# A change to a kernel

A Trainium2 kernel in raw Bass. Each change is traced through the code before it is run; then its result is given, and at the end why.

## The inputs

From the reference program:

~~~python
D_MODEL = 1024
BATCH = 1
SEQ = 256
DEPTH = 1
HEAD_DIM = 64
DA_HEADS = 4
DA_QK = DA_HEADS * 2 * HEAD_DIM
DA_V = DA_HEADS * 2 * HEAD_DIM
NA_HEADS = 8
NA_W = NA_HEADS * HEAD_DIM
GRID_W = 64
NA_ROWS = 8
NA_COLS = 16
Q_BLOCK = 128
D_FF = int(math.ceil(8 * D_MODEL / 3 / 256) * 256)
IN_COLS = 2 * DA_QK + DA_V + 3 * NA_W + 2 * D_MODEL
EPS = 1e-6
NEG = -1e30
MLA_HEADS = 8
MLA_NOPE_DIM = 64
MLA_ROPE_DIM = 32
MLA_QK_DIM = MLA_NOPE_DIM + MLA_ROPE_DIM
MLA_V_DIM = 64
MLA_WIDTH = MLA_HEADS * MLA_V_DIM
MLA_Q_RANK = 384
MLA_KV_RANK = 256
ROPE_THETA = 10000.0
GLA_HEADS = 4
GLA_DV = D_MODEL // 2
GLA_DK = GLA_DV // 2
GLA_HEAD_K = GLA_DK // GLA_HEADS
GLA_HEAD_V = GLA_DV // GLA_HEADS
GLA_GATE_RANK = 16
GLA_GATE_TAU = 16.0
GLA_CHUNK = 64
D_FF_2 = -(-8 * D_MODEL // (3 * 256)) * 256
NORM_EPS = 1e-6
IN_SIZES = (MLA_Q_RANK, MLA_KV_RANK, MLA_ROPE_DIM,
            GLA_DK, GLA_DK, GLA_DV, GLA_GATE_RANK, GLA_DV,
            D_MODEL, D_MODEL)
def setup_inputs(seed=0):
    out = dict(first_inputs(seed))
    for name, value in second_inputs(seed + 1).items():
        if name != "x":
            out[name + "_2"] = value
    return out
def setup_inputs(seed=0):
    import zlib
    import numpy as np
    out = dict(_drawn_inputs(seed))
    spreads = {}
    factors = {'subln_w': 3.056,
     'rpb': 2.714,
     'post_mix_w': 2.982,
     'pre_ffn_w': 3.124,
     'post_ffn_w': 4.538,
     'ln_mix_2': 6.456,
     'mla_norm_cq_2': 8.0,
     'mla_norm_ckv_2': 8.0,
     'gla_b_gate_2': 6.942,
     'gla_norm_2': 8.0,
     'ln_ffn_2': 16.566,
     'final_norm_2': 8.075}
    for name, (base, spread) in spreads.items():
        noise = np.random.default_rng([zlib.crc32(name.encode()), seed]).standard_normal(out[name].shape)
        drawn = base * np.exp(spread * noise) if base else spread * noise
        out[name] = __import__('jax').numpy.asarray(drawn.astype(out[name].dtype))
    for name, factor in factors.items():
        out[name] = (out[name] * factor).astype(out[name].dtype)
    return out
~~~

## The kernel

This version passes the check below. Parts that the changes do not touch are left out, as marked.

~~~python
import math
from contextlib import ExitStack
import concourse.bass as bass
# ... lines 4 to 9 stand in the diff
ACT = mybir.ActivationFunctionType
AX = mybir.AxisListType
P = 128
SEQ = 256
TOKS = SEQ // P
D = 1024
KD = D // P
D_FF = 2816
KF = D_FF // P
EPS = 1e-6
# ... lines 20 to 22 left out
GRID, NA_ROWS, NA_COLS = 64, 8, 16
RPB_ROW, RPB_HEAD = 2 * NA_COLS - 1, (2 * NA_ROWS - 1) * (2 * NA_COLS - 1)
MLA_H, NOPE, ROPE, MLA_QK, MLA_V = 8, 64, 32, 96, 64
# ... lines 26 to 31 stand in the diff
    ("qk_a", ("w_in",), KD, ((0, 0, 512, 0), (0, 512, 512, 512))),
# ... lines 33 to 54 left out
    ("up25", ("ffn_w_gate_2", "ffn_w_up_2"), KD, ((0, 2560, 256, 0), (1, 2560, 256, 256))),
# ... lines 56 to 61 stand in the diff
    UNITS += [(_s[0], kt) for kt in range(_s[2])]
def timeline(last=None):
    out = []
    def do(*step):
        return ("do",) + step
# ... lines 67 to 79 left out
    def whole(name, t, inside=None, behind=6):
# ... lines 81 to 87 stand in the diff
        whole(f"{up}0", 1, do("ffn_turn", f"{up}0", 0), 4)
# ... lines 89 to 100 left out
        for t in range(TOKS):
            for kt in range(tail, KF):
                out.append(("mm", down, t, kt))
                if nxt and (t, kt) == (1, KF - 2):
                    out.append(do("norm_turn", nxt, 0))
# ... lines 106 to 116 stand in the diff
    q[0].append(do("q_b_turn", 0))
# ... lines 118 to 190 left out
def program(nc, known, last, ins, out):
# ... lines 192 to 194 left out
    with ctx:
        def tick(name, key=None, by=1):
            if name not in sems:
                sems[name] = ctx.enter_context(nc.semaphore(name))
            counts[name] = counts.get(name, 0) + by
            marks[name, key] = counts[name]
            return sems[name], by
        def at(name, key=None):
            if name not in sems:
                sems[name] = ctx.enter_context(nc.semaphore(name))
            return sems[name], known.get((name, key), 1) if known else 1
        def last_of(name):
            return sems[name], counts[name]
        def sb(name, shape, dtype=F32, scope=ctx):
            return scope.enter_context(nc.sbuf_tensor(name, shape, dtype))
        hi = sb("weights_high", [P, RING, 1024], F32R)
        with ExitStack() as s:
            raw = sb("weights_raw", [P, RING, 1024], F32, s)
        lo = sb("weights_low", [P, RING, 1024], F32R)
# ... lines 214 to 220 stand in the diff
        lam = sb("lambda", [P, 4])
# ... lines 222 to 230 left out
        after = sb("sum_after", [P, P])
        lmask = sb("level_mask", [P, 7, GLA_CHUNK])
        def sb1(name, shape, dtype=F32):
            return sb(name, shape, dtype, att1)
        with ExitStack() as att1:
# ... lines 236 to 242 left out
            PT1 = sb1("probs_T_1", [P, 2, 512])
# ... lines 244 to 250 stand in the diff
        with ExitStack() as s:
# ... lines 252 to 275 left out
        with ExitStack() as s:
# ... lines 277 to 282 left out
            vm = sb("v_latent", [P, TOKS, 512], F32, s)
# ... lines 284 to 292 stand in the diff
        aux = [ctx.enter_context(nc.psum_tensor(f"aux{i}", [P, 512], F32)) for i in range(4)]
        def acc_of(t):
            return acc[:, 2 * t:2 * t + 2, :]
        free_col = [0]
        cols = {}
        def stat(key, n=1):
            if key not in cols:
                cols[key] = free_col[0]
                free_col[0] += n
                assert free_col[0] <= 256
            return stats[:, cols[key]:cols[key] + n]
        def operand(name, kt):
# ... lines 305 to 314 left out
            return hT, kt
# ... lines 316 to 321 stand in the diff
            if st[0] == "mm" and st[2] == TOKS - 1:
# ... lines 323 to 350 left out
        def _(sp):
# ... lines 352 to 354 left out
            def bc(ap, n=P):
                return ap.to_broadcast([n, ap.shape[-1]]) if ap.shape[0] == 1 else ap
            def load_small(dst, src, key):
                sp.dma_start(dst, src).then_inc(*tick("small_loaded", key, 16))
            def weights(u):
                name, kt = UNITS[u]
                slot = u % RING
                if u >= RING:
                    sp.wait_ge(*at(*slot_free(u - RING)))
                for m, c, w, d in SC[name][3]:
# ... lines 365 to 379 stand in the diff
            flat = gates1.rearrange("p g t d -> p (g t d)")
# ... lines 381 to 388 left out
            for u in range(RING, n_units):
                weights(u)
                if u == FIRST["gate_b"] + 4:
                    sp.wait_ge(*at("scored", ("da", 7)))
                    for t in range(TOKS):
                        sp.dma_start(x[:, t, :], dram["x"][0, t * P:(t + 1) * P, :])\
# ... lines 395 to 404 stand in the diff
                    sp.wait_ge(*at("pool", "bias_masked"))
                    for g in range(2):
# ... lines 407 to 412 stand in the diff
                    src = x[:, t, :]
                else:
                    sp.wait_ge(*at("normed", ("final", t)))
                    src = row[:, t, :]
                sp.dma_start(out[0, t * P:(t + 1) * P, :], src).then_inc(*tick("stored", t, 16))
            sp.wait_ge(*at("stored", TOKS - 1))
        @block.scalar
        def _(act):
            split = [0]
            def advance(n):
# ... lines 423 to 430 stand in the diff
                act.wait_ge(*at("turned", key))
                nc.scalar.activation(dst[0][:, kt0:kt0 + n, t * P:(t + 1) * P],
                                     aux[bank][:, 0:n * P].rearrange("p (k s) -> p k s", k=n), ACT.Copy,
                                     scale=scale).then_inc(*tick("turned_high", key))
            def sum_squares(src, junk, key):
                nc.scalar.activation(junk, src, ACT.Square, accum_out=stat(("ss", key))).then_inc(
# ... lines 437 to 498 stand in the diff
                    for n in range(2):
# ... lines 500 to 503 left out
                elif kind == "norm_turn":
                    tag, t = a
# ... lines 506 to 519 stand in the diff
# ... lines 520 to 618 left out
                elif kind == "gla_output":
                    t, = a
                    act.wait_ge(*at("gla_done", ("out", t)))
                    nc.scalar.activation(ob2[:, t, :], aux[t][:, :], ACT.Square).then_inc(*tick("act", ("gla_sq", t)))
                elif kind == "mla_turn":
                    t, = a
                    for b in range(4):
                        act.wait_ge(*at("turned", ("mla", t, b)))
                        dst = (qmT, kmT)[b // 2]
# ... lines 628 to 633 stand in the diff
# ... lines 634 to 640 left out
        def _(pe):
# ... lines 642 to 650 left out
            def turn(key, bank, tiles, read):
                into(bank)
                for n, src in enumerate(tiles):
                    w = src.shape[-1]
                    i = nc.tensor.transpose(aux[bank][0:w, n * P:(n + 1) * P], src, ident[:, :])
                i.then_inc(*tick("turned", key))
                reader[bank] = read
            def slices(ap, n):
                return [ap[:, k * P:(k + 1) * P] for k in range(n)]
# ... lines 660 to 690 left out
# ... lines 691 to 700 stand in the diff
                    pe.wait_ge(*at("acc_act", ("qk_a", t)))
                    for b, r in ((0, ("vec", ("q_a", t))), (1, ("turned_out", ("k_a", t)))):
                        turn(("qk_a", t, b), 2 * t + b, slices(row[:, t, 512 * b:512 * b + 512], 4), r)
                elif kind in ("q_b_turn", "k_b_turn"):
                    t, = a
                    pe.wait_ge(*at("acc_act", ("v_a_q_b" if kind == "q_b_turn" else "k_b_v_b", t)))
# ... lines 707 to 862 left out
                elif kind == "mla_turn":
# ... lines 864 to 866 left out
                    pe.wait_ge(*at("acc_act", ("ukv", t)))
                    for b in range(4):
                        src = (row[:, t, 0:768].rearrange("p (h d) -> p h d", h=MLA_H), ktm[:, t, :, :])[b // 2]
# ... lines 870 to 877 stand in the diff
        @block.vector
        def _(dve):
            split = [0]
            def advance(n):
# ... lines 882 to 891 stand in the diff
                dve.wait_ge(*last_of("vec_chain"))
            def signal(i, name, key, wait=False):
                i.then_inc(*tick(name, key))
                if wait:
                    dve.wait_ge(*last_of(name))
            def turned_low(key, bank, n, dst, kt0, t, scale=1.0):
                dve.wait_ge(*at("turned_high", key))
                s = slice(t * P, (t + 1) * P)
                nc.vector.scalar_tensor_tensor(dst[1][:, kt0:kt0 + n, s],
# ... lines 901 to 911 stand in the diff
                a0, a1 = acc[:, 2 * t, :], acc[:, 2 * t + 1, :]
# ... lines 913 to 927 stand in the diff
                    dve.wait_ge(*at(*(("act", ("gate", "gate_a", t)) if name == "branch_a" else
# ... lines 929 to 931 left out
                elif name in ("branch_b", "mla_o"):
                    g = gates1[:, 1, t, :] if name == "branch_b" else ga2[:, t, :]
                    dve.wait_ge(*at(*(("act", ("gate", "gate_b", t)) if name == "branch_b" else
                                      ("acc_act", ("gate_a2", t)))))
                    signal(nc.vector.scalar_tensor_tensor(two(g), two(g), 1.0, acc_of(t), ALU.add, ALU.mult),
                           "acc_vec", (name, t), True)
# ... lines 938 to 952 stand in the diff
                elif name.startswith("up"):
                    w = SC[name][3][0][2]
# ... lines 955 to 972 stand in the diff
                    then(nc.vector.tensor_tensor(r[:, 1, 1, :], kr[:, t, 0, :], sin[:, t, :], ALU.mult))
                    then(nc.vector.tensor_tensor(kr[:, t, 0, :], r[:, 0, 0, :], r[:, 1, 0, :], ALU.subtract))
                    then(nc.vector.tensor_tensor(kr[:, t, 1, :], r[:, 0, 1, :], r[:, 1, 1, :], ALU.add))
                elif name == "gla_og":
# ... lines 977 to 984 stand in the diff
# ... lines 985 to 993 left out
                    signal(nc.vector.tensor_tensor(q[:, :, 16:32], A[:, :, 16:32], B[:, :, 16:32], ALU.add),
# ... lines 995 to 1013 stand in the diff
# ... lines 1014 to 1016 left out
                elif kind == "qk_a_turn":
                    t, = a
                    dve.wait_ge(*at("turned", ("qk_a", t, 0)))
# ... lines 1020 to 1065 left out
                elif kind == "da_norm":
                    qt, = a
                    dve.wait_ge(*at("act", ("da_sq", qt)))
                    signal(nc.vector.tensor_reduce(stat(("ss", ("da", qt)), 4),
                                                   ob1.rearrange("p (h d) -> p h d", h=4), AX.X, ALU.add),
                           "sumsq_vec", ("da", qt))
                elif kind == "da_heads":
                    qt, = a
                    dve.wait_ge(*at("rstd", ("da", qt)))
# ... lines 1075 to 1083 stand in the diff
                    if kind == "na":
                        dve.wait_ge(*at("turned", ("y", "da", 1) if qt == 0 else ("y", "na", 0)))
# ... lines 1086 to 1162 left out
                elif kind == "gla_output":
                    t, = a
                    dve.wait_ge(*at("act", ("gla_sq", t)))
# ... lines 1166 to 1174 stand in the diff
                    m = nc.vector.memset(inv[:, i:i + 1], 1.0 / (10000.0 ** (i / 16)))
# ... lines 1176 to 1196 left out
                for n in range(2):
                    m = nc.vector.tensor_tensor_reduce(out=lam_in[:, 2 * n, :], in0=lam_in[:, 2 * n, :],
# ... lines 1199 to 1210 stand in the diff
                elif st[0] == "take":
# ... lines 1212 to 1217 left out
        def _(pool):
            g = nc.gpsimd
            def then(i):
                i.then_inc(*tick("pool_chain"))
                pool.wait_ge(*last_of("pool_chain"))
            def done(i, name, key):
                i.then_inc(*tick(name, key))
                pool.wait_ge(*last_of(name))
            def rstd(sem, key, n, width=1):
                pool.wait_ge(*at(sem, key))
# ... lines 1228 to 1250 stand in the diff
                    done(g.tensor_scalar(gz[:, :, :], gz[:, :, :], 1.0, 1.0, ALU.mult, ALU.add), "pool", "one_plus")
# ... lines 1252 to 1265 left out
                elif kind == "gla_state":
                    pool.wait_ge(*at("vec", ("level", len(LEVELS))))
                    for c in range(2):
                        s = slice(c * 64, c * 64 + 64)
                        for hb in range(2):
                            done(g.tensor_copy(AT[s, :, :, hb, c, :].rearrange("p t f i -> p (t f) i"), AC[s, hb, :, :]), "pool", "attn_blocks")
# ... lines 1272 to 1279 stand in the diff
            done(g.affine_select(out=ident[:, :], in_=ident[:, :], compare_op=ALU.not_equal, fill=1.0, base=0,
                            pattern=[[-1, P]], channel_multiplier=1), "pool", "ident")
            for t in range(TOKS):
# ... lines 1283 to 1289 stand in the diff
            pool.wait_ge(*at("bias_loaded", (1, NA_HEADS - 1)))
# ... lines 1291 to 1371 left out
~~~

## The check

Each version is built for the chip and then run in the instruction-level simulator with its race detector on. The run must end, and the outputs must be finite and agree with the reference within bounds. A version can fail by a data race, a semaphore race, a deadlock, NaN or inf, wrong values, a read of memory that it has not written, or a refusal by the build. The simulator fills memory that was never written with NaN and refuses most reads of bytes that still belong to an earlier tile. The race detector takes semaphore waits and drains, with what follows from them, as order. Queue order serves between TensorE's matmuls and transposes, except in the row-tile case below; on another engine it does not order a compute instruction's write after an earlier compute instruction's read, whatever the distance. It also counts as data races, when nothing orders them, two engines on one PSUM bank and 32-partition quadrant, reads included; two matmuls from different row tiles of one tiling mode into one bank and quadrant; and two Pool instructions in which different Q7 cores both read or both write the same 16 partitions, the cores being counted from each operand's start partition. A wait on an engine's compute instruction covers its earlier compute instructions. Most reads of SBUF or PSUM bytes last written under another tensor's name are refused, padding included.

## Change 1, to the kernel above

~~~diff
--- before.py
+++ after.py
@@ -4,6 +4,7 @@
 from concourse import mybir
 F32 = mybir.dt.float32
 F32R = mybir.dt.float32r
+BF16 = mybir.dt.bfloat16
 I32 = mybir.dt.int32
 U32 = mybir.dt.uint32
 ALU = mybir.AluOpType
@@ -26,6 +27,9 @@
 Q_RANK, KV_RANK = 384, 256
 GLA_H, GLA_DK, GLA_DV, GLA_CHUNK = 4, 64, 128, 64
 LEVELS = (32, 16, 8, 4, 2, 1)
+GAIN_COLS = {"pre_mix_w": (0, 8), "pre_ffn_w": (8, 8), "ln_mix_2": (16, 8), "ln_ffn_2": (24, 8),
+             "mla_norm_cq_2": (32, 3), "mla_norm_ckv_2": (35, 2), "subln_w": (37, 1), "gla_norm_2": (38, 1)}
+N_GAIN = 39
 RING = 9
 LAG = 3
 SUPER = [
@@ -56,6 +60,20 @@
     ("down2", ("ffn_w_down_2",), KF, ((0, 0, 512, 0), (0, 512, 512, 512))),
 ]
 SC = {s[0]: s for s in SUPER}
+def gain_col(name, kt):
+    if name == "branch_a":
+        return 37
+    if name == "gla_o":
+        return 38
+    if name in ("uq", "ukv"):
+        return (32 if name == "uq" else 35) + kt
+    if name in ("latent", "gla_qkv", "gla_og", "gate_a2", "gate_b2"):
+        return 16 + kt
+    if name in ("branch_b", "out", "down", "mla_o", "out2", "down2"):
+        return None
+    if name.startswith("up"):
+        return (24 if name.startswith("up2") and len(name) == 4 else 8) + kt
+    return kt
 FIRST, UNITS = {}, []
 for _s in SUPER:
     FIRST[_s[0]] = len(UNITS)
@@ -81,7 +99,7 @@
         for kt in range(SC[name][2]):
             out.append(("mm", name, t, kt))
             if inside and kt == behind:
-                out.append(inside)
+                out.extend(inside if isinstance(inside, list) else [inside])
         out.append(("take", name, t))
     def ffn(up, down, tag, nxt):
         whole(f"{up}0", 0, do("norm_turn", tag, 1), 6)
@@ -106,11 +124,9 @@
             if nxt and t == 1:
                 out.append(("ahead", FIRST[down] + KF + 5))
             out.append(("take", down, t))
-    out.append(do("first_norm", 0))
+    out.append(do("norm_turn", "mix", 0))
     out.append(("ahead", 1))
-    out.append(do("norm_turn", "mix", 0))
-    out.append(do("first_norm", 1))
-    whole("qk_a", 0, do("norm_turn", "mix", 1), 3)
+    whole("qk_a", 0, [do("norm_turn", "mix", 1), do("stats", "mix", 0), do("stats", "mix", 1)], 3)
     whole("qk_a", 1, do("setup"), 1)
     mm("v_a_q_b", 2, [[do("qk_a_turn", 0)], [do("qk_a_turn", 1)]], 1, 4)
     q = [[] for _ in range(24)]
@@ -214,7 +230,9 @@
         row = sb("row", [P, TOKS, D])
         hT = [sb("h_high", [P, KD, SEQ], F32R), sb("h_low", [P, KD, SEQ], F32R)]
         yT = [sb("y_high", [P, KD, SEQ], F32R), sb("y_low", [P, KD, SEQ], F32R)]
-        gain = sb("gain", [P, 2, D])
+        gain = sb("gain", [P, D])
+        gcol = sb("gain_columns", [P, N_GAIN])
+        grow = sb("gain_rows", [N_GAIN, P])
         ident = sb("ident", [P, P])
         stats = sb("stats", [P, 256])
         half = sb("minus_half", [P, 4])
@@ -244,7 +262,6 @@
             ob1 = sb1("heads_1", [P, 512])
             gates1 = sb1("gates_1", [P, 2, TOKS, D])
             lam_in = sb1("lambda_in", [P, 4, HD])
-            sub_w = sb1("subln_bc", [P, P])
             dist = sb1("distance", [P, TOKS, SEQ])
             nbias = sb1("minus_bias", [P, NA_HEADS, 6, GRID])
         x = sb("x", [P, TOKS, D])
@@ -284,9 +301,6 @@
             kr = sb("k_rope", [P, TOKS, 2, 16], F32, s)
             rt = sb("rope_tmp", [P, 2, MLA_H, 2, 16], F32, s)
             ob2 = sb("heads_2", [P, TOKS, 512], F32, s)
-            cq_w = sb("norm_cq_bc", [P, Q_RANK], F32, s)
-            ckv_w = sb("norm_ckv_bc", [P, KV_RANK], F32, s)
-            gln_w = sb("gla_norm_bc", [P, GLA_DV], F32, s)
             gb_w = sb("gla_bias_bc", [P, 256], F32, s)
             wg2 = sb("gla_gate2", [16, 256], F32, s)
         acc = ctx.enter_context(nc.psum_tensor("acc", [P, 4, 512], F32))
@@ -316,6 +330,7 @@
         OPERAND_READY = {"qk_a": "mix", "branch_a": "y_da", "branch_b": "y_na", "out": "merged", "up0": "ffn",
                          "latent": "mix2", "uq": "latent", "ukv": "latent", "gla_o": "y_gla", "mla_o": "y_mla",
                          "out2": "merged2", "up20": "ffn2"}
+        TURN_READY = {"ffn": ("residual", "out"), "mix2": ("residual", "down"), "ffn2": ("residual", "out2")}
         used_before, n_used = [], 0
         for st in steps:
             used_before.append(n_used)
@@ -365,15 +380,12 @@
                     src = dram[SC[name][1][m]][0, kt * P:(kt + 1) * P, c:c + w]
                     sp.dma_start(raw[:, slot, d:d + w], src).then_inc(*tick(f"raw_loaded{slot}", u, 16))
             load_x(0)
-            sp.dma_start(gain[:, 0, :], bc(dram["pre_mix_w"])).then_inc(*tick("gain0", "mix", 16))
             weights(0)
             load_x(1)
             for u in range(1, RING):
                 weights(u)
-            sp.dma_start(gain[:, 1, :], bc(dram["post_mix_w"])).then_inc(*tick("gain1", "out", 16))
             for n, name in enumerate(("lambda_q1", "lambda_k1", "lambda_q2", "lambda_k2")):
                 load_small(lam_in[:, n, :], bc(dram[name]), name)
-            load_small(sub_w[:, :], bc(dram["subln_w"]), "subln_w")
             for t in range(TOKS):
                 load_small(pos_i[:, t:t + 1], dram["positions_2"][:, t * P:(t + 1) * P].rearrange("a p -> p a"),
                            "positions")
@@ -395,10 +407,7 @@
                             .then_inc(*tick("x_again", None, 16))
                 if u == FIRST["up0"] + 4 and last != 1:
                     sp.wait_ge(*at("merged", ("merged", 1)))
-                    for key, dst, src in (("cq", cq_w, bc(dram["mla_norm_cq_2"])),
-                                          ("ckv", ckv_w, bc(dram["mla_norm_ckv_2"])),
-                                          ("gln", gln_w, bc(dram["gla_norm_2"])),
-                                          ("gb", gb_w, bc(dram["gla_b_gate_2"])),
+                    for key, dst, src in (("gb", gb_w, bc(dram["gla_b_gate_2"])),
                                           ("gate2", wg2, dram["gla_w_gate2_2"][0])):
                         sp.dma_start(dst[:, :], src).then_inc(*tick("small2_loaded", None, 16))
                 if u == 20:
@@ -407,6 +416,7 @@
                         for t in range(TOKS):
                             sp.dma_start(gates1[:, g, t, :], bc(dram["b_gate"][:, g * D:(g + 1) * D]))\
                                 .then_inc(*tick("gate_bias", None, 16))
+                    sp.dma_start(gain[:, :], bc(dram["post_mix_w"])).then_inc(*tick("gain", "out", 16))
             for t in range(TOKS):
                 if last == 1:
                     sp.wait_ge(*at("residual", ("down", t)))
@@ -423,8 +433,12 @@
                 while split[0] < min(n, n_units):
                     u = split[0]
                     w = unit_width(UNITS[u][0])
+                    g = gain_col(*UNITS[u])
                     act.wait_ge(*at(f"raw_loaded{u % RING}", u))
-                    nc.scalar.activation(hi[:, u % RING, 0:w], raw[:, u % RING, 0:w], ACT.Copy)\
+                    if g is not None:
+                        act.wait_ge(*at("gains", int(g >= KD)))
+                    nc.scalar.activation(hi[:, u % RING, 0:w], raw[:, u % RING, 0:w], ACT.Copy,
+                                         scale=1.0 if g is None else gcol[:, g:g + 1])\
                         .then_inc(*tick("high_ready", u))
                     split[0] += 1
             def turned_high(key, bank, n, dst, kt0, t, scale=1.0):
@@ -437,62 +451,71 @@
                     *tick("sumsq", key))
             def pre_norm(tag, t):
                 sum_squares(x[:, t, :], row[:, t, :], (tag, t))
+            def scaled(key, t):
+                act.wait_ge(*at("rstd", (key, t)))
+                return stat(("rstd", (key, t)))
             def take(name, t):
                 a0, a1 = acc[:, 2 * t, :], acc[:, 2 * t + 1, :]
                 if name not in ("branch_a", "branch_b", "gla_o", "mla_o", "out2", "down2"):
                     act.wait_ge(*at("mm_done", (name, t)))
                 if name == "qk_a":
-                    nc.scalar.activation(row[:, t, :].rearrange("p (b c) -> p b c", b=2), acc_of(t), ACT.Copy)\
-                        .then_inc(*tick("acc_act", (name, t)))
+                    nc.scalar.activation(row[:, t, :].rearrange("p (b c) -> p b c", b=2), acc_of(t), ACT.Copy,
+                                         scale=scaled("mix", t)).then_inc(*tick("acc_act", (name, t)))
                 elif name in ("v_a_q_b", "k_b_v_b"):
                     act.wait_ge(*at("turned", ("qk_a", t, 1) if name == "v_a_q_b" else ("q_b", t)))
-                    nc.scalar.activation(row[:, t, 0:512], a1 if name == "v_a_q_b" else a0, ACT.Copy)\
-                        .then_inc(*tick("acc_act", (name, t)))
+                    nc.scalar.activation(row[:, t, 0:512], a1 if name == "v_a_q_b" else a0, ACT.Copy,
+                                         scale=scaled("mix", t)).then_inc(*tick("acc_act", (name, t)))
                 elif name in ("gate_a", "gate_b"):
                     g = gates1[:, int(name == "gate_b"), t, :]
                     act.wait_ge(*at("vec", ("gate_sum", name, t)))
                     nc.scalar.activation(g, g, ACT.Tanh, scale=0.5).then_inc(*tick("act", ("gate", name, t)))
                 elif name in ("gate_a2", "gate_b2"):
                     g = (ga2 if name == "gate_a2" else gb2)[:, t, :]
-                    nc.scalar.activation(g.rearrange("p (b c) -> p b c", b=2), acc_of(t), ACT.Tanh, scale=0.5)\
-                        .then_inc(*tick("acc_act", (name, t)))
+                    act.wait_ge(*at("half", ("mix2", t)))
+                    nc.scalar.activation(g.rearrange("p (b c) -> p b c", b=2), acc_of(t), ACT.Tanh,
+                                         scale=stat(("half", ("mix2", t)))).then_inc(*tick("acc_act", (name, t)))
                 elif name in ("out", "down"):
-                    sum_squares(acc_of(t), row[:, t, :].rearrange("p (b c) -> p b c", b=2), ("post_" + name, t))
+                    junk = fe[:, t, :].bitcast(BF16)
+                    sum_squares(acc_of(t), junk.rearrange("p (b c) -> p b c", b=2), ("post_" + name, t))
                 elif name.startswith("up"):
                     w = SC[name][3][0][2]
                     if name[-1] != "0":
                         act.wait_ge(*at("turned", (name[:-1] + str(int(name[-1]) - 1), t)))
-                    nc.scalar.activation(fe[:, t, 0:w], a0[:, 0:w], ACT.Tanh, scale=0.5)\
+                    tag = "ffn2" if len(name) == 4 else "ffn"
+                    act.wait_ge(*at("half", (tag, t)))
+                    nc.scalar.activation(fe[:, t, 0:w], a0[:, 0:w], ACT.Tanh, scale=stat(("half", (tag, t))))\
                         .then_inc(*tick("act", ("ffn_tanh", name, t)))
                 elif name == "latent":
-                    sum_squares(a0[:, 0:Q_RANK], row[:, t, 0:Q_RANK], ("cq", t))
-                    sum_squares(a1[:, 0:KV_RANK], row[:, t, Q_RANK:Q_RANK + KV_RANK], ("ckv", t))
+                    sum_squares(a0[:, 0:Q_RANK], ob2[:, t, 0:Q_RANK], ("cq", t))
+                    sum_squares(a1[:, 0:KV_RANK], ob2[:, t, 0:KV_RANK], ("ckv", t))
                 elif name == "gla_qkv":
-                    nc.scalar.activation(gqk[:, t, :], a0, ACT.Copy).then_inc(*tick("acc_act", (name, t)))
+                    nc.scalar.activation(gqk[:, t, :], a0, ACT.Copy, scale=scaled("mix2", t))\
+                        .then_inc(*tick("acc_act", (name, t)))
                 elif name == "gla_og":
-                    nc.scalar.activation(lr[:, t, :], a1[:, 0:16], ACT.Copy).then_inc(*tick("act", ("lr", t)))
-                    nc.scalar.activation(sil[:, t, :], a0, ACT.Tanh, scale=0.5)\
+                    nc.scalar.activation(lr[:, t, :], a1[:, 0:16], ACT.Copy, scale=scaled("mix2", t))\
+                        .then_inc(*tick("act", ("lr", t)))
+                    act.wait_ge(*at("half", ("mix2", t)))
+                    nc.scalar.activation(sil[:, t, :], a0, ACT.Tanh, scale=stat(("half", ("mix2", t))))\
                         .then_inc(*tick("act", ("og_tanh", t)))
                 elif name == "uq":
                     act.wait_ge(*at("turned", ("latent", t, 1)))
+                    act.wait_ge(*at("minus_cq", t))
                     nc.scalar.activation(row[:, t, 0:768].rearrange("p (b c) -> p b c", b=2),
-                                         acc_of(t)[:, :, 0:384], ACT.Copy, scale=-1.0)\
+                                         acc_of(t)[:, :, 0:384], ACT.Copy, scale=stat(("minus", ("cq", t))))\
                         .then_inc(*tick("acc_act", (name, t)))
                 elif name == "ukv":
+                    act.wait_ge(*at("rstd", ("ckv", t)))
                     nc.scalar.activation(
                         ktm[:, t, :, 0:NOPE].rearrange("p (b h) d -> p b h d", b=2),
-                        acc_of(t).rearrange("p b (h d) -> p b h d", d=P)[:, :, :, 0:NOPE], ACT.Copy)\
-                        .then_inc(*tick("acc_act", (name, t)))
-                nxt = {"out": "ffn", "down": "mix2", "out2": "ffn2", "down2": "final"}.get(name)
-                if nxt and not (last == 1 and name == "down"):
+                        acc_of(t).rearrange("p b (h d) -> p b h d", d=P)[:, :, :, 0:NOPE], ACT.Copy,
+                        scale=stat(("rstd", ("ckv", t)))).then_inc(*tick("acc_act", (name, t)))
+                elif name == "down2":
                     act.wait_ge(*at("residual", (name, t)))
-                    pre_norm(nxt, t)
-            GAIN0 = {"mix": ("ffn", "pre_ffn_w"), "ffn": ("mix2", "ln_mix_2"), "mix2": ("ffn2", "ln_ffn_2")}
-            GAIN1 = {"ffn": ("down", "post_ffn_w"), "mix2": ("final", "final_norm_2")}
+                    pre_norm("final", t)
+            GAIN = {"ffn": ("down", "post_ffn_w"), "mix2": ("final", "final_norm_2")}
             def step(kind, *a):
-                if kind == "first_norm":
-                    act.wait_ge(*at(f"x_loaded{a[0]}"))
-                    pre_norm("mix", a[0])
+                if kind == "stats":
+                    pre_norm(*a)
                 elif kind == "setup":
                     act.wait_ge(*at("vec", "sin_args"))
                     nc.scalar.activation(sin[:, :, :], sin[:, :, :], ACT.Sin)
@@ -506,14 +529,13 @@
                     for b in range(2):
                         turned_high((tag, t, b), 2 * t + b, 4, hT, 4 * b, t,
                                     0.5 if tag.startswith("merged") else 1.0)
-                    if t == TOKS - 1:
-                        for n, table in enumerate((GAIN0, GAIN1)):
-                            if tag in table:
-                                key, src = table[tag]
-                                src = ins[src]
-                                src = src if len(src.shape) == 2 else src.rearrange("(a n) -> a n", a=1)
-                                act.dma_start(gain[:, n, :], src.to_broadcast([P, D]))\
-                                    .then_inc(*tick(f"gain{n}", key, 16))
+                    if tag in ("ffn", "mix2", "ffn2"):
+                        pre_norm(tag, t)
+                    if t == TOKS - 1 and tag in GAIN:
+                        key, src = GAIN[tag]
+                        src = ins[src]
+                        src = src if len(src.shape) == 2 else src.rearrange("(a n) -> a n", a=1)
+                        act.dma_start(gain[:, :], src.to_broadcast([P, D])).then_inc(*tick("gain", key, 16))
                 elif kind == "qk_a_turn":
                     t, = a
                     act.wait_ge(*at("turned", ("qk_a", t, 1)))
@@ -628,6 +650,14 @@
                         nc.scalar.activation(dst[:, 4 * (b % 2):4 * (b % 2) + 4, t * P:(t + 1) * P],
                                              aux[b][0:MLA_QK, :].rearrange("p (k s) -> p k s", k=4), ACT.Copy)\
                             .then_inc(*tick("turned_out", ("mla", t, b)))
+            def load_gains(name):
+                c, n = GAIN_COLS[name]
+                src = ins[name].rearrange("a (n p) -> (a n) p", p=P)
+                act.dma_start(grow[c:c + n, :], src).then_inc(
+                    *tick("first_gain" if c == 0 else "gain_rows", None, 16))
+            load_gains("pre_mix_w")
+            for name in list(GAIN_COLS)[1:]:
+                load_gains(name)
             for i, st in enumerate(steps):
                 if st[0] == "mm":
                     advance(ahead_of(i))
@@ -691,10 +721,15 @@
             def step(kind, *a):
                 if kind == "norm_turn":
                     tag, t = a
-                    src = ("merged", (tag, t)) if tag.startswith("merged") else ("normed", (tag, t))
-                    pe.wait_ge(*at(*src))
+                    if tag.startswith("merged"):
+                        pe.wait_ge(*at("merged", (tag, t)))
+                        src = row
+                    else:
+                        pe.wait_ge(*(at(f"x_loaded{t}") if tag == "mix" else
+                                     at("residual", (TURN_READY[tag][1], t))))
+                        src = x
                     for b in range(2):
-                        turn((tag, t, b), 2 * t + b, slices(row[:, t, 512 * b:512 * b + 512], 4),
+                        turn((tag, t, b), 2 * t + b, slices(src[:, t, 512 * b:512 * b + 512], 4),
                              ("turned_low", (tag, t, b)))
                 elif kind == "qk_a_turn":
                     t, = a
@@ -870,8 +905,19 @@
                         turn(("mla", t, b), b, [src[:, 4 * (b % 2) + n, :] for n in range(4)],
                              ("turned_out", ("mla", t, b)))
             pe.wait_ge(*at("pool", "ident"))
-            for n in range(32):
-                nc.tensor.transpose(aux[3][:, 0:P], ident[:, :], ident[:, :])
+            def turn_gains(n):
+                nc.tensor.transpose(aux[3][:, 0:n], grow[0:n, :], ident[0:n, 0:n])\
+                    .then_inc(*tick("gains_turned", n))
+            for n in range(12):
+                nc.tensor.transpose(aux[2][:, 0:P], ident[:, :], ident[:, :])
+            pe.wait_ge(*at("first_gain"))
+            turn_gains(KD)
+            for n in range(12):
+                nc.tensor.transpose(aux[2][:, 0:P], ident[:, :], ident[:, :])
+            pe.wait_ge(*at("gain_rows"))
+            pe.wait_ge(*at("gains", 0))
+            turn_gains(N_GAIN)
+            reader[3] = ("gains", 1)
             for st in steps:
                 if st[0] not in ("take", "ahead"):
                     (product if st[0] == "mm" else step)(*st[1:])
@@ -882,10 +928,16 @@
                 while split[0] < min(n, n_units):
                     u = split[0]
                     w = unit_width(UNITS[u][0])
+                    g = gain_col(*UNITS[u])
                     dve.wait_ge(*at("high_ready", u))
-                    nc.vector.tensor_tensor(lo[:, u % RING, 0:w], raw[:, u % RING, 0:w],
-                                            hi[:, u % RING, 0:w].bitcast(F32), ALU.subtract)\
-                        .then_inc(*tick("low_ready", u))
+                    if g is None:
+                        i = nc.vector.tensor_tensor(lo[:, u % RING, 0:w], raw[:, u % RING, 0:w],
+                                                    hi[:, u % RING, 0:w].bitcast(F32), ALU.subtract)
+                    else:
+                        i = nc.vector.scalar_tensor_tensor(lo[:, u % RING, 0:w], raw[:, u % RING, 0:w],
+                                                           gcol[:, g:g + 1], hi[:, u % RING, 0:w].bitcast(F32),
+                                                           ALU.mult, ALU.subtract)
+                    i.then_inc(*tick("low_ready", u))
                     split[0] += 1
             def then(i):
                 i.then_inc(*tick("vec_chain"))
@@ -901,11 +953,9 @@
                                                aux[bank][:, 0:n * P].rearrange("p (k s) -> p k s", k=n), scale,
                                                dst[0][:, kt0:kt0 + n, s].bitcast(F32), ALU.mult, ALU.subtract)\
                     .then_inc(*tick("turned_low", key))
-            def normed(tag, t, g):
-                dve.wait_ge(*at("rstd", (tag, t)))
-                dve.wait_ge(*at(f"gain{g}", tag))
-                nc.vector.scalar_tensor_tensor(row[:, t, :], x[:, t, :], stat(("rstd", (tag, t))), gain[:, g, :],
-                                               ALU.mult, ALU.mult).then_inc(*tick("normed", (tag, t)))
+            def scaled(key, t):
+                dve.wait_ge(*at("rstd", (key, t)))
+                return stat(("rstd", (key, t)))
             def bcast(ap, n):
                 return ap.rearrange("p (k o) -> p k o", o=1).to_broadcast([P, ap.shape[1], n])
             def take(name, t):
@@ -913,15 +963,19 @@
                 dve.wait_ge(*at("mm_done", (name, t)))
                 two = lambda ap: ap.rearrange("p (b c) -> p b c", b=2)
                 if name == "v_a_q_b":
-                    signal(nc.vector.tensor_copy(va[:, t, :], a0), "acc_vec", (name, t))
+                    signal(nc.vector.tensor_scalar(va[:, t, :], a0, scaled("mix", t), None, ALU.mult),
+                           "acc_vec", (name, t))
                 elif name == "k_b_v_b":
-                    signal(nc.vector.tensor_copy(vb[:, t, :], a1), "acc_vec", (name, t))
+                    signal(nc.vector.tensor_scalar(vb[:, t, :], a1, scaled("mix", t), None, ALU.mult),
+                           "acc_vec", (name, t))
                 elif name == "gla_qkv":
-                    signal(nc.vector.tensor_copy(gv[:, t, :], a1), "acc_vec", (name, t))
+                    signal(nc.vector.tensor_scalar(gv[:, t, :], a1, scaled("mix2", t), None, ALU.mult),
+                           "acc_vec", (name, t))
                 elif name in ("gate_a", "gate_b"):
                     g = gates1[:, int(name == "gate_b"), t, :]
                     dve.wait_ge(*at("gate_bias"))
-                    i = nc.vector.tensor_tensor(two(g), acc_of(t), two(g), ALU.add)
+                    i = nc.vector.scalar_tensor_tensor(two(g), acc_of(t), scaled("mix", t), two(g),
+                                                       ALU.mult, ALU.add)
                     i.then_inc(*tick("vec", ("gate_sum", name, t)))
                 elif name in ("branch_a", "gla_o"):
                     g = gates1[:, 0, t, :] if name == "branch_a" else gb2[:, t, :]
@@ -938,15 +992,13 @@
                     signal(nc.vector.tensor_tensor(row[:, t, :], row[:, t, :], g, ALU.add),
                            "merged", ("merged" if name == "branch_b" else "merged2", t))
                 elif name in ("out", "down"):
-                    dve.wait_ge(*at("rstd", ("post_" + name, t)))
-                    dve.wait_ge(*at("gain1", name))
-                    signal(nc.vector.scalar_tensor_tensor(two(row[:, t, :]), acc_of(t),
-                                                          stat(("rstd", ("post_" + name, t))), two(gain[:, 1, :]),
-                                                          ALU.mult, ALU.mult), "acc_vec", (name, t), True)
+                    dve.wait_ge(*at("gain", name))
+                    signal(nc.vector.tensor_tensor(two(row[:, t, :]), acc_of(t), two(gain[:, :]), ALU.mult),
+                           "acc_vec", (name, t), True)
                     if name == "out":
                         dve.wait_ge(*at("x_again"))
-                    signal(nc.vector.tensor_tensor(x[:, t, :], x[:, t, :], row[:, t, :], ALU.add),
-                           "residual", (name, t))
+                    signal(nc.vector.scalar_tensor_tensor(x[:, t, :], row[:, t, :], scaled("post_" + name, t),
+                                                          x[:, t, :], ALU.mult, ALU.add), "residual", (name, t))
                 elif name in ("out2", "down2"):
                     i = nc.vector.tensor_tensor(two(x[:, t, :]), acc_of(t), two(x[:, t, :]), ALU.add)
                     i.then_inc(*tick("residual", (name, t)))
@@ -955,18 +1007,20 @@
                     e = fe[:, t, 0:w]
                     dve.wait_ge(*at("act", ("ffn_tanh", name, t)))
                     then(nc.vector.scalar_tensor_tensor(e, e, 1.0, a0[:, 0:w], ALU.add, ALU.mult))
-                    signal(nc.vector.scalar_tensor_tensor(e, e, 0.5, a1[:, 0:w], ALU.mult, ALU.mult),
-                           "acc_vec", (name, t))
+                    tag = "ffn2" if len(name) == 4 else "ffn"
+                    dve.wait_ge(*at("half_square", (tag, t)))
+                    signal(nc.vector.scalar_tensor_tensor(e, e, stat(("half_square", (tag, t))), a1[:, 0:w],
+                                                          ALU.mult, ALU.mult), "acc_vec", (name, t))
                 elif name == "latent":
+                    dve.wait_ge(*at("sumsq", ("mix2", t)))
+                    for s, src in ((slice(0, Q_RANK), a0[:, 0:Q_RANK]),
+                                   (slice(Q_RANK, Q_RANK + KV_RANK), a1[:, 0:KV_RANK])):
+                        i = nc.vector.tensor_copy(row[:, t, s], src)
+                    signal(i, "vec", ("latent", t))
                     dve.wait_ge(*at("small2_loaded"))
-                    for key, g, s, src in (("cq", cq_w, slice(0, Q_RANK), a0[:, 0:Q_RANK]),
-                                           ("ckv", ckv_w, slice(Q_RANK, Q_RANK + KV_RANK), a1[:, 0:KV_RANK])):
-                        dve.wait_ge(*at("rstd", (key, t)))
-                        i = nc.vector.scalar_tensor_tensor(row[:, t, s], src, stat(("rstd", (key, t))), g[:, :],
-                                                           ALU.mult, ALU.mult)
-                    signal(i, "vec", ("latent", t))
-                    signal(nc.vector.tensor_copy(kr[:, t, :, :].rearrange("p a b -> p (a b)"),
-                                                 a1[:, KV_RANK:KV_RANK + ROPE]), "acc_vec", (name, t), True)
+                    signal(nc.vector.tensor_scalar(kr[:, t, :, :].rearrange("p a b -> p (a b)"),
+                                                   a1[:, KV_RANK:KV_RANK + ROPE], scaled("mix2", t), None, ALU.mult),
+                           "acc_vec", (name, t), True)
                     r = rt[:, 0, 0:2, :, :]
                     then(nc.vector.tensor_tensor(r[:, 0, :, :], kr[:, t, :, :], cos2[:, t, :, :], ALU.mult))
                     then(nc.vector.tensor_tensor(r[:, 1, 0, :], kr[:, t, 1, :], sin[:, t, :], ALU.mult))
@@ -977,8 +1031,6 @@
                     s = sil[:, t, :]
                     dve.wait_ge(*at("act", ("og_tanh", t)))
                     signal(nc.vector.scalar_tensor_tensor(s, s, 1.0, a0, ALU.add, ALU.mult), "acc_vec", (name, t))
-                    if t == 0:
-                        signal(nc.vector.tensor_scalar(gln_w[:, :], gln_w[:, :], 0.5, None, ALU.mult), "vec", "gln")
                 elif name == "uq":
                     dve.wait_ge(*at("acc_act", (name, t)))
                     q = row[:, t, 0:768].rearrange("p (h d) -> p h d", h=MLA_H)[:, :, NOPE:MLA_QK]
@@ -995,19 +1047,19 @@
                            "vec", ("q_rotated", t), True)
                 elif name == "ukv":
                     dve.wait_ge(*at("acc_act", (name, t)))
-                    signal(nc.vector.tensor_copy(
+                    signal(nc.vector.tensor_scalar(
                         vm[:, t, :].rearrange("p (b h d) -> p b h d", b=2, h=4),
-                        acc_of(t).rearrange("p b (h d) -> p b h d", d=P)[:, :, :, NOPE:P]), "acc_vec", (name, t))
+                        acc_of(t).rearrange("p b (h d) -> p b h d", d=P)[:, :, :, NOPE:P], scaled("ckv", t), None,
+                        ALU.mult), "acc_vec", (name, t))
                     k = kr[:, t, :, :].rearrange("p a b -> p (a b)").rearrange("p (o d) -> p o d", o=1)\
                         .to_broadcast([P, MLA_H, ROPE])
                     signal(nc.vector.tensor_copy(ktm[:, t, :, NOPE:MLA_QK], k), "vec", ("k_rotated", t))
-                nxt = {"out": "ffn", "down": "mix2", "out2": "ffn2", "down2": "final"}.get(name)
-                if nxt and not (last == 1 and name == "down"):
-                    normed(nxt, t, 1 if nxt == "final" else 0)
+                if name == "down2":
+                    dve.wait_ge(*at("gain", "final"))
+                    nc.vector.scalar_tensor_tensor(row[:, t, :], x[:, t, :], scaled("final", t), gain[:, :],
+                                                   ALU.mult, ALU.mult).then_inc(*tick("normed", ("final", t)))
             def step(kind, *a):
-                if kind == "first_norm":
-                    normed("mix", a[0], 0)
-                elif kind == "setup":
+                if kind == "setup":
                     setup()
                 elif kind == "norm_turn":
                     tag, t = a
@@ -1075,9 +1127,7 @@
                     o = ob1.rearrange("p (h d) -> p h d", h=4)
                     signal(nc.vector.tensor_tensor(o, row[:, qt, 512:1024].rearrange("p (h d) -> p h d", h=4),
                                                    bcast(stat(("rstd", ("da", qt)), 4), P), ALU.mult),
-                           "vec", ("heads", "da", qt), True)
-                    signal(nc.vector.tensor_tensor(o, o, sub_w.rearrange("p (o d) -> p o d", o=1)
-                                                   .to_broadcast([P, 4, P]), ALU.mult), "vec", ("y", "da", qt))
+                           "vec", ("y", "da", qt))
                 elif kind == "head_norm":
                     kind, qt = a
                     dve.wait_ge(*at("pv_done", (kind, 4 * qt + 3)))
@@ -1166,9 +1216,9 @@
                     o = ob2[:, t, :].rearrange("p (h d) -> p h d", h=4)
                     signal(nc.vector.tensor_reduce(stat(("ss", ("gla", t)), 4), o, AX.X, ALU.add),
                            "sumsq_vec", ("gla", t))
-                    dve.wait_ge(*at("rstd", ("gla", t)))
+                    dve.wait_ge(*at("gla_scale", t))
                     signal(nc.vector.tensor_tensor(o, aux[t].rearrange("p (h d) -> p h d", h=4),
-                                                   bcast(stat(("rstd", ("gla", t)), 4), P), ALU.mult),
+                                                   bcast(stat(("scale", ("gla", t)), 4), P), ALU.mult),
                            "vec", ("gla_heads", t))
             def setup():
                 for i in range(16):
@@ -1199,12 +1249,17 @@
                                                        in1=lam_in[:, 2 * n + 1, :], scale=1.0, scalar=0.0, op0=ALU.mult,
                                                        op1=ALU.add, accum_out=lam[:, n:n + 1])
                     signal(m, "vec", "lambda_dots")
-                nc.vector.tensor_scalar(sub_w[:, :], sub_w[:, :], 0.8, None, ALU.mult)
                 dve.wait_ge(*at("pool", "iota"))
                 nc.vector.scalar_tensor_tensor(dist[:, :, :], dist[:, :, :], -1.0, dist[:, :, :], ALU.mult, ALU.max)
                 dve.wait_ge(*at("act", "lambda_exp"))
                 then(nc.vector.tensor_tensor(lam[:, 2:3], lam[:, 0:1], lam[:, 1:2], ALU.subtract))
                 signal(nc.vector.tensor_scalar(lam[:, 2:3], lam[:, 2:3], 0.8 - 0.6, None, ALU.add), "vec", "lambda", True)
+            dve.wait_ge(*at("gains_turned", KD))
+            signal(nc.vector.tensor_copy(gcol[:, 0:KD], aux[3][:, 0:KD]), "gains", 0)
+            dve.wait_ge(*at("gains_turned", N_GAIN))
+            nc.vector.tensor_copy(gcol[:, KD:37], aux[3][:, KD:37])
+            nc.vector.tensor_scalar(gcol[:, 37:38], aux[3][:, 37:38], 0.8, None, ALU.mult)
+            signal(nc.vector.tensor_scalar(gcol[:, 38:39], aux[3][:, 38:39], 0.5, None, ALU.mult), "gains", 1)
             for i, st in enumerate(steps):
                 if st[0] == "mm":
                     advance(ahead_of(i))
@@ -1228,23 +1283,39 @@
                 ms = stat(("ms", key), width)
                 then(g.tensor_scalar(ms, stat(("ss", key), width), 1.0 / n, EPS, ALU.mult, ALU.add))
                 done(g.tensor_tensor(stat(("rstd", key), width), ms, half[:, 0:width], ALU.pow), "rstd", key)
+            def halves(key, square):
+                r, h = stat(("rstd", key)), stat(("half", key))
+                done(g.tensor_scalar(h, r, 0.5, 0.0, ALU.mult, ALU.add), "half", key)
+                if square:
+                    done(g.tensor_tensor(stat(("half_square", key)), h, r, ALU.mult), "half_square", key)
+            def latent_rstd(key, n):
+                t = key[1]
+                pool.wait_ge(*at("sumsq", key))
+                ms, ev = stat(("ms", key)), stat(("eps", ("mix2", t)))
+                then(g.tensor_scalar(ms, stat(("ss", key)), 1.0 / n, 0.0, ALU.mult, ALU.add))
+                then(g.tensor_tensor(ms, ms, ev, ALU.add))
+                done(g.tensor_tensor(stat(("rstd", key)), ms, half[:, 0:1], ALU.pow), "rstd", key)
+                if key[0] == "cq":
+                    done(g.tensor_scalar(stat(("minus", key)), stat(("rstd", key)), -1.0, 0.0, ALU.mult, ALU.add),
+                         "minus_cq", t)
             def take(name, t):
                 if name in ("out", "down"):
                     rstd("sumsq", ("post_" + name, t), D)
                 elif name == "latent":
-                    rstd("sumsq", ("cq", t), Q_RANK)
-                    rstd("sumsq", ("ckv", t), KV_RANK)
-                elif name == "gla_og":
-                    pool.wait_ge(*at("acc_vec", (name, t)))
-                    pool.wait_ge(*at("vec", "gln"))
-                    s = sil[:, t, :].rearrange("p (h d) -> p h d", h=4)
-                    done(g.tensor_tensor(s, s, gln_w.rearrange("p (o d) -> p o d", o=1).to_broadcast([P, 4, GLA_DV]),
-                                    ALU.mult), "pool", ("silu", t))
-                nxt = {"out": "ffn", "down": "mix2", "out2": "ffn2", "down2": "final"}.get(name)
-                if nxt and not (last == 1 and name == "down"):
-                    rstd("sumsq", (nxt, t), D)
+                    latent_rstd(("cq", t), Q_RANK)
+                    latent_rstd(("ckv", t), KV_RANK)
+                elif name == "down2":
+                    rstd("sumsq", ("final", t), D)
             def step(kind, *a):
-                if kind == "da_norm":
+                if kind == "norm_turn":
+                    tag, t = a
+                    if tag in ("ffn", "mix2", "ffn2"):
+                        rstd("sumsq", (tag, t), D)
+                        halves((tag, t), tag != "mix2")
+                        if tag == "mix2":
+                            then(g.tensor_scalar(stat(("eps", (tag, t))), stat(("ms", (tag, t))), EPS, 0.0,
+                                                 ALU.mult, ALU.add))
+                elif kind == "da_norm":
                     rstd("sumsq_vec", ("da", a[0]), GLA_DV, 4)
                 elif kind == "decay_logits":
                     pool.wait_ge(*at("act", "exp_abs_z"))
@@ -1272,8 +1343,11 @@
                 elif kind == "gla_output":
                     t, = a
                     rstd("sumsq_vec", ("gla", t), GLA_DV, 4)
+                    pool.wait_ge(*at("acc_vec", ("gla_og", t)))
+                    r = stat(("rstd", ("mix2", t)))
+                    done(g.tensor_tensor(stat(("scale", ("gla", t)), 4), stat(("rstd", ("gla", t)), 4),
+                                         r.to_broadcast([P, 4]), ALU.mult), "gla_scale", t)
                     pool.wait_ge(*at("vec", ("gla_heads", t)))
-                    pool.wait_ge(*at("pool", ("silu", t)))
                     done(g.tensor_tensor(ob2[:, t, :], ob2[:, t, :], sil[:, t, :], ALU.mult), "pool", ("y", "gla", t))
             then(g.memset(half[:, :], -0.5))
             then(g.memset(ident[:, :], 0.0))
@@ -1283,7 +1357,6 @@
                 rstd("sumsq", ("mix", t), D)
             done(g.iota(dist[:, :, :], pattern=[[-P, TOKS], [1, SEQ]], base=0, channel_multiplier=-1,
                    allow_small_or_imprecise_dtypes=True), "pool", "iota")
-            pool.wait_ge(*at("normed", ("mix", 1)))
             for T in (qaT, qbT):
                 for n in range(2):
                     done(g.memset(T[64 - 64 * n:128 - 64 * n, n, :, :], 0.0), "pool", "q_zero")
~~~

### Trace

1. Hunks in order.
- `BF16`, `GAIN_COLS`, `gain_col`: one gain column per weight unit.
- `whole` takes a list. The `first_norm` steps go and `stats` steps arrive after matmul index 3 of `qk_a`.
- `gain` shrinks to one row table. `gcol` and `grow` are new; `sub_w`, `cq_w`, `ckv_w` and `gln_w` go.
- `TURN_READY` is new. The SP queue drops several loads and loads `post_mix_w` into `gain` at u == 20.
- ACT: `advance` scales by `gcol`. The takes scale by `rstd` or `half`. `out`/`down` squares write junk into `fe`, and `latent` squares write into `ob2`. `pre_norm` moves into `norm_turn`.
- PE: turns raw `x`; two gain transposes go into aux[3], and dummies into aux[2].
- DVE: `lo` by `scalar_tensor_tensor`, takes scaled, `out`/`down`/`latent` reordered, gain columns copied out at the start.
- Pool: `halves`, `latent_rstd`, `gla_scale`; the `normed` wait before the q memsets goes.

2. Gain columns. Who writes `gcol` before ACT's unit 0 reads it? ACT's DMA queue fills `grow[0:8]` and `first_gain` reaches 16. PE waits for it and transposes `grow[0:8]` into aux[3] columns 0 to 7. DVE waits `gains_turned` for KD, copies, and raises `gains` 0. ACT waits `at("gains", int(g >= KD))`. The second transpose waits for all seven `gain_rows` loads (7 × 16 = 112) and for `gains` 0, so its write to aux[3] follows DVE's read. Columns 37 and 38 get 0.8 and 0.5. `lo` on DVE comes after `high_ready`, itself after `gains`. The other DMAs write partitions 8 to 38 of `grow`, apart from the first transpose's 0 to 7. This chain holds.

3. Index check of `gain_col`. "uq" kt 0..2 gives 32..34 and "ukv" kt 0..1 gives 35..36. "up0" kt 7 gives 15. "up25" has length 4, so kt 7 gives 31. "up2" has length 3 and takes base 8, correctly. Highest column 38 < 39.

4. First norms. Does `pre_norm("mix", t)` read `x` without an `x_loaded` wait? ACT has by then run `norm_turn` mix 0 and 1, each waiting on `turned`, whose PE instructions followed `x_loaded0` and `x_loaded1`. The junk in `row[:, t, :]` is overwritten by `take("qk_a", t)` only after `scaled("mix", t)` waits `rstd`, which Pool raises after `sumsq`. Ordered both ways.

5. Algebra. The up path gives (tanh(r·a0/2)+1)·a0·(r²/2)·a1, which is silu(r·a0)·r·a1. The latent uses 1/sqrt(mean raw² + EPS·ms), equal to the product of the two norms since ms = 1/r². The GLA output multiplies by r once through `gla_scale`, and the 0.5 sits in column 38. The values agree with the old form.

6. `gain` reuse. Does ACT's DMA of `post_ffn_w` overwrite `gain` while DVE reads it for out, t = 1? ACT waits `turned` ("ffn", 1, b); PE turned after `residual` ("out", 1), which DVE raises after its gain product. Closed by that `TURN_READY` wait.

7. The take of `out`, t = 0: acc banks 0 and 1. ACT runs `act.wait_ge(*at("mm_done", (name, t)))`, then `sum_squares(acc_of(t), junk..., ("post_" + name, t))`, an ACTIVATE reading both banks on 128 partitions. DVE runs `dve.wait_ge(*at("mm_done", (name, t)))`, `dve.wait_ge(*at("gain", name))`, then `nc.vector.tensor_tensor(two(row[:, t, :]), acc_of(t), two(gain[:, :]), ALU.mult)`, reading the same two banks. What keeps them apart? Before the change, `dve.wait_ge(*at("rstd", ("post_" + name, t)))` stood in front of DVE's read, and `rstd` follows `sumsq`. Now `scaled("post_" + name, t)` is evaluated as an argument of the following instruction, after the product. The wait therefore comes one instruction too late.

8. Could the `gain` wait stand in? For "out" the increment is a DMA issued by SP at u == 20, unrelated to ACT's square. For "down" it is a DMA issued by ACT in `norm_turn` ffn t = 1, long before ACT reaches the down squares. Neither follows the square. In the other direction, ACT waits on nothing from DVE's product between `mm_done` and its square; the code between shows no such line. The two reads are unordered both ways. The Trainium skill's PSUM page says any two of these engines on one bank and quadrant collide, reads against reads included. The check counts that as a data race. The next trip, t = 1, repeats it on banks 2 and 3, and `down` does so again for both t.

9. The take of `latent`. DVE waits `mm_done`, then `sumsq` for ("mix2", t), then copies a0[:, 0:384] and a1[:, 0:256]. ACT's squares of a0 and a1 carry keys ("cq", t) and ("ckv", t). The ("mix2", t) square was issued earlier on ACT, in `norm_turn`, so its mark is lower than theirs and a wait on it covers only what precedes it. DVE's copies and ACT's squares meet in banks 2t and 2t+1 unordered. The old waits on `rstd` for cq and ckv had come first. A second conflict of the same kind.

10. Remaining places. In `v_a_q_b`, ACT reads a0 or a1 and DVE the other bank, so the banks differ. `up` DVE waits `ffn_tanh`. `ukv` DVE waits `acc_act`. The `gla_og` read by DVE waits `og_tanh`, which follows ACT's read of a1. In `gate_a` only DVE reads acc. `gla_scale` and `minus_cq` each have a producer. The Pool memsets of qaT and qbT lose the `normed` wait; whether their bytes overlap something is in lines left out. The bf16 junk in `fe` needs 512 fp32 per token; that declaration is not printed.

11. Weighing. The `out` take comes first in the timeline, and the missing order between ACT's square and DVE's product on banks 2t and 2t+1 holds on every schedule, because both are released by the same `mm_done`. `latent` follows with the same fault. Values would likely be right in simulation, but the detector should report the bank conflict. Nothing printed points to a build refusal or a deadlock ahead of it. The forecast is a data race at the `out` take.

Verdict before the run: it fails with a data race (chance of passing: 6 in 100).

### Result

The version failed with a data race.

~~~text
PsumBankConflict: PSUM bank conflict (core 0): DVE READ(acc) and the earlier Activation READ(acc) both use PSUM bank 0, partitions 0-31, and nothing orders them: the earlier instruction is Activation instruction #154 and engine DVE is only synchronized with Activation instructions through #153.
Prior Instruction I-1204 : ACT Activation wait:S[mm_done]>=15 out=[dt.bfloat16@silu_tmp_set:[[2048, 128], [1, 1024]], dt.float32@stats_set+68:[[256, 128], [1, 1]]] in=[dt.float32@acc_set:[[2048, 128], [1, 1024]], 0, 1, 0] func=ActivationFunctionType.Square  update:S[sumsq]++1
Current Instruction I-6935 : DVE TensorTensor wait:S[gain]>=16 out=[dt.float32@row_set:[[2048, 128], [1, 1024]]] in=[dt.float32@acc_set:[[2048, 128], [1, 1024]], dt.float32@gain_set:[[1024, 128], [1, 1024]]] op=AluOpType.mult  update:S[acc_vec]++1
~~~

## Trying a fix

Steps 7 and 8 found this: I-1204 is ACT's square of `acc`, #154, and I-6935 DVE's product, held by `S[gain]>=16` but covered only through #153. The product needs its own square's `sumsq` first. Step 9's `latent` copies get the wait for ("ckv", t).

~~~diff
--- before.py
+++ after.py
@@ -993,4 +993,5 @@
                            "merged", ("merged" if name == "branch_b" else "merged2", t))
                 elif name in ("out", "down"):
+                    dve.wait_ge(*at("sumsq", ("post_" + name, t)))
                     dve.wait_ge(*at("gain", name))
                     signal(nc.vector.tensor_tensor(two(row[:, t, :]), acc_of(t), two(gain[:, :]), ALU.mult),
@@ -1013,5 +1014,5 @@
                                                           ALU.mult, ALU.mult), "acc_vec", (name, t))
                 elif name == "latent":
-                    dve.wait_ge(*at("sumsq", ("mix2", t)))
+                    dve.wait_ge(*at("sumsq", ("ckv", t)))
                     for s, src in ((slice(0, Q_RANK), a0[:, 0:Q_RANK]),
                                    (slice(Q_RANK, Q_RANK + KV_RANK), a1[:, 0:KV_RANK])):
~~~

Each DVE read of `acc` now follows ACT's squares, and the ("ckv", t) mark also covers the earlier cq and mix2 squares. Those squares wait for nothing that DVE does later, so no cycle arises. No tensor, column or increment is added. `acc_vec` now also follows the squares, which protects the banks against later matmuls. The remaining risk is a later fault that stopped runs never reached, such as junk in `fe` or `ob2` against left-out lines. Chance of passing: 83 in 100.

The patched version failed with a data race.

~~~text
RaceCondition: Single-core race (core 0)
WRITE(heads_2) without proper synchronization with prior op WRITE(heads_2) which is Activation instruction #274, but this WRITE is only synchronized with Activation instructions through #268.
Prior Instruction I-1516 : ACT Activation wait:S[mm_done]>=31 out=[dt.float32@heads_2_set:[[1024, 128], [1, 384]], dt.float32@stats_set+78:[[256, 128], [1, 1]]] in=[dt.float32@acc_set:[[2048, 128], [1, 384]], 0, 1, 0] func=ActivationFunctionType.Square  update:S[sumsq]++1
Current Instruction I-1517 : ACT Activation out=[dt.float32@heads_2_set:[[1024, 128], [1, 256]], dt.float32@stats_set+79:[[256, 128], [1, 1]]] in=[dt.float32@acc_set+512:[[2048, 128], [1, 256]], 0, 1, 0] func=ActivationFunctionType.Square  update:S[sumsq]++1
~~~

### A second try, on top of the first

The `acc` bank conflict is gone, and a second fault that it hid now shows. I-1516 is ACT's cq square, #274, which writes 384 columns of `ob2` at one token. I-1517, the ckv square, writes 256 columns from the same start, and this write is ordered only through #268. Between them stands only `a1[:, 0:KV_RANK]` as the next operand and no wait. Before the change the junk went to `row` at columns 0 to 383 and 384 to 639, which are disjoint; the change's move to `ob2` set both at 0. Offsets alone cannot part them, since 384 + 256 = 640 exceeds 512 columns. A wait for the cq square's `sumsq` mark orders the writes and leaves the layout as it is. The printed junk of `out` and `down` lies in a different token slice of `fe` for each t.

~~~diff
--- before.py
+++ after.py
@@ -488,4 +488,5 @@
                 elif name == "latent":
                     sum_squares(a0[:, 0:Q_RANK], ob2[:, t, 0:Q_RANK], ("cq", t))
+                    act.wait_ge(*at("sumsq", ("cq", t)))
                     sum_squares(a1[:, 0:KV_RANK], ob2[:, t, 0:KV_RANK], ("ckv", t))
                 elif name == "gla_qkv":
~~~

The ckv square starts only after the cq square has raised `sumsq`, so the two writes of `ob2` are ordered. The cq square waits for `mm_done` alone, and `sumsq` is raised by ACT's squares, so no cycle or miscount arises. DVE and Pool keep their marks. The later write of `ob2` in `gla_output` likely follows through DVE's waits. The risk is another fault in the second half, around `gla_scale`, `gla_output` or the final norm, which no run has reached. Chance of passing: 80 in 100.

The patched version passed the check.

The pass confirms both orders in the check; the patched version was not run on a chip. The patch cures the `acc` conflicts and orders the two junk writes. It gives up some overlap: the copy of a0 in `latent` now waits for the square of a1 as well, and the ckv square waits for the cq square. No run tested the `latent` wait on DVE alone. The forecast of the later write of `ob2` rested on left-out lines.

## Why change 1 failed

The deciding rule for `acc` is in the check and on the Trainium skill's PSUM page: two engines on one bank and quadrant collide, reads included. Before the change, the waits for `rstd` protected these lines in `out`, `down` and `latent`: Pool raises `rstd` only after the square's `sumsq`, and they stood in front of DVE's read.

The second fault falls under another rule of the check: outside TensorE, two writes of the same bytes need a wait or a drain that orders them, even from one engine and even where nothing reads the result. Disjoint columns of `row` made such a wait needless before the change.

A chip would be harmed by the first fault if the reads overlap: that page measures `PSUM_COLLISION` and wrong data for ScalarE and VectorE reading one bank. For the second, the printed lines show only junk at stake, so by those lines the wait of the second try satisfies the check and changes no value that is used. This kernel on a chip: not run.

The trace in hindsight. Steps 7 and 8 decided the first failure. The result bears out step 8: neither `gain` nor anything unseen orders the two reads. Step 9's conflict was never shown by a run: the first run stopped before it, and both tries carry the `latent` wait.

Step 1 lists that the `latent` squares write into `ob2`, but no step compares their columns; the first try's run found that overlap.

Step 10 left the `fe` size and the bytes under `qaT` and `qbT` to lines left out. The first message settles the size: a `silu_tmp_set` row of 2048 bf16 elements is 512 fp32 for each of the two tokens. The patched version leaves the memsets as the change made them and passes, so the check finds no race there.

To carry over. When a scale is moved from a PSUM read to a later instruction, check whether the wait that came with it was also what kept that read off a bank and quadrant that another engine is accessing, since even reads against reads collide on trn2. When junk outputs move to another tensor, check that they are still disjoint there or are ordered by a wait or a drain.
